# A change to a kernel

A Trainium2 kernel in Tile for eight cores. Each change is traced through the code before it is run; then its result is given, and at the end why.

## The inputs

From the reference program:

~~~python
D_MODEL = 1024
BATCH = 1
SEQ = 512
DEPTH = 1
CHUNK = 64
Q_BLOCK = 128
MEM_LEN = 256
HEAD_DIM = 64
BR_W = 512
N_BRANCH = 4
A_HEADS = BR_W // (2 * HEAD_DIM)
F_HEADS = BR_W // HEAD_DIM
CONV_W = BR_W
CONV_K = 31
SC_W = BR_W
SC_K = 3
IN_COLS = 3 * BR_W + (3 * BR_W + F_HEADS) + 2 * CONV_W + 3 * SC_W
X_HEADS = 4
X_HEAD_DIM = 128
X_W = X_HEADS * X_HEAD_DIM
D_FF = 2816
FFN_K = 3
EPS = 1e-6
kernel_name = "hybrid_parallel_gated_streaming_encoder"
_drawn_inputs = setup_float32
def setup_float32(seed: int = 0) -> dict:
    key = jax.random.key(0)
    ks = iter(jax.random.split(key, 48))
    L, D = DEPTH, D_MODEL
    def nrm(shape, scale):
        return jax.random.normal(next(ks), shape, jnp.float32) * scale
    def gain(shape):
        return 1.0 + nrm(shape, 0.05)
    return {
        "x": nrm((BATCH, SEQ, D), 1.0),
        "mem": nrm((BATCH, MEM_LEN, D), 1.0),
        "norm_mix_pre": gain((L, D)),
        "norm_mix_post": gain((L, D)),
        "w_in": nrm((L, D, IN_COLS), D ** -0.5),
        "b_fgt": 2.0 + nrm((L, F_HEADS), 0.1),
        "lam_q1": nrm((L, HEAD_DIM), 0.1),
        "lam_k1": nrm((L, HEAD_DIM), 0.1),
        "lam_q2": nrm((L, HEAD_DIM), 0.1),
        "lam_k2": nrm((L, HEAD_DIM), 0.1),
        "diff_norm": gain((L, 2 * HEAD_DIM)),
        "b_glu": nrm((L, 2 * CONV_W), 0.02),
        "conv_dw": nrm((L, CONV_K, CONV_W), CONV_K ** -0.5),
        "conv_dw_b": nrm((L, CONV_W), 0.02),
        "conv_ln_g": gain((L, CONV_W)),
        "conv_ln_b": nrm((L, CONV_W), 0.02),
        "sc_w": nrm((L, SC_K, SC_W), SC_K ** -0.5),
        "w_branch": nrm((L, N_BRANCH, BR_W, D), BR_W ** -0.5),
        "w_gate": nrm((L, D, N_BRANCH * D), D ** -0.5),
        "b_gate": nrm((L, N_BRANCH * D), 0.02),
        "w_out": nrm((L, D, D), D ** -0.5),
        "norm_x_pre": gain((L, D)),
        "norm_x_post": gain((L, D)),
        "norm_mem": gain((L, D)),
        "w_xq": nrm((L, D, X_W), D ** -0.5),
        "w_xkv": nrm((L, D, 2 * X_W), D ** -0.5),
        "w_xo": nrm((L, X_W, D), X_W ** -0.5),
        "norm_ffn_pre": gain((L, D)),
        "norm_ffn_post": gain((L, D)),
        "w_up": nrm((L, D, 2 * D_FF), D ** -0.5),
        "ffn_dw": nrm((L, FFN_K, 2 * D_FF), FFN_K ** -0.5),
        "ffn_dw_b": nrm((L, 2 * D_FF), 0.02),
        "w_down": nrm((L, D_FF, D), D_FF ** -0.5),
    }
def setup_float32(seed=0):
    import zlib
    import numpy as np
    out = dict(_drawn_inputs(seed))
    spreads = {}
    factors = {'b_fgt': 40.664,
     'lam_q1': 200.0,
     'lam_k2': 200.0,
     'b_glu': 7.569,
     'conv_dw_b': 4.499,
     'conv_ln_g': 2.99,
     'conv_ln_b': 8.0,
     'b_gate': 8.0,
     'ffn_dw_b': 4.171,
     'diff_norm': 3.879,
     'lam_k1': 8.0}
    for name, (base, spread) in spreads.items():
        noise = np.random.default_rng([zlib.crc32(name.encode()), seed]).standard_normal(out[name].shape)
        drawn = base * np.exp(spread * noise) if base else spread * noise
        out[name] = __import__('jax').numpy.asarray(drawn.astype(out[name].dtype))
    for name, factor in factors.items():
        out[name] = (out[name] * factor).astype(out[name].dtype)
    return out
def setup_inputs():
    return {k: jnp.asarray(v).astype(jnp.bfloat16) for k, v in setup_float32(0).items()}
~~~

## The kernel

This version passes the check below. Parts that the changes do not touch are left out, as marked.

~~~python
from concourse import mybir
import concourse.bass as bass
from concourse.libnrt import PhysicalAddress, logical_to_physical_core_id, get_dma_mask_from_physical
BF = mybir.dt.bfloat16
F32 = mybir.dt.float32
A = mybir.AluOpType
ACTF = mybir.ActivationFunctionType
AX = mybir.AxisListType
G = [list(range(8))]
EPS = 1e-6
SH = ("core_a", "core_b", "hbm")
def input_shard_spec():
    return {
        "w_branch": (None, None, None, SH),
        "w_xkv": (None, None, SH),
        "w_down": (None, SH, None),
        "conv_dw": (None, None, SH),
        "conv_dw_b": (None, SH),
        "conv_ln_g": (None, SH),
        "conv_ln_b": (None, SH),
        "sc_w": (None, None, SH),
    }
def kernel(tc, ins, outs):
    nc = tc.nc
    V, S, P, T, SY = nc.vector, nc.scalar, nc.gpsimd, nc.tensor, nc.sync
# ... lines 26 to 33 left out
    def after(i, j):
        tc.add_manual_dep(i.ins, j.ins.name, dep_sync, reason="pace")
    def order(i, j):
        tc.add_manual_dep(i.ins, j.ins.name, dep_order, reason="order")
    class Holder:
        def __init__(self, ins):
            self.ins = ins
    class Pinned:
        def __init__(self, eng):
            self.eng, self.last = eng, None
        def __getattr__(self, name):
            f = getattr(self.eng, name)
            def call(*a, **kw):
                i = f(*a, **kw)
                if self.last is not None:
                    order(i, self.last)
                self.last = i
                return i
            return call
    V, S, T, P = Pinned(nc.vector), Pinned(nc.scalar), Pinned(nc.tensor), Pinned(nc.gpsimd)
    ppid = nc.gpsimd.partition_id()
    from contextlib import ExitStack
    with ExitStack() as es:
        C = es.enter_context(tc.sbuf_pool(name="c", bufs=1))
        W = es.enter_context(tc.sbuf_pool(name="w", bufs=1))
        K = es.enter_context(tc.sbuf_pool(name="k", bufs=1))
        R = es.enter_context(tc.sbuf_pool(name="r", bufs=2))
        PM = es.enter_context(tc.psum_pool(name="pm", bufs=2))
        PA = es.enter_context(tc.psum_pool(name="pa", bufs=3))
        PT = es.enter_context(tc.psum_pool(name="pt", bufs=2))
        PS = es.enter_context(tc.psum_pool(name="ps", bufs=1))
        def mm(shape=(128, 512), dt=F32):
            return PM.tile(list(shape), dt, tag="mm", name="mm")
        def sc_(shape=(128, 512), dt=F32):
            return PA.tile(list(shape), dt, tag="sc", name="sc")
        def tp(shape=(128, 1024), dt=BF):
            return PT.tile(list(shape), dt, tag="tp", name="tp")
        def sm(shape=(128, 512), dt=F32):
            return PS.tile(list(shape), dt, tag="sm", name="sm")
        warm = C.tile([128, 512], BF, name="warm")
        V.memset(warm[:], 0.0)
        ident = C.tile([128, 128], BF, name="ident")
        P.memset(ident[:], 1.0)
        P.affine_select(out=ident[:], in_=ident[:], pattern=[[-1, 128]], compare_op=A.is_equal, fill=0.0, base=0, channel_multiplier=1)
        epsc = C.tile([128, 1], F32, name="epsc")
        V.memset(epsc[:], EPS)
        prow = C.tile([8, 128], BF, name="prow")
        V.memset(prow[:], 0.0)
        prow2 = C.tile([24, 128], BF, name="prow2")
        V.memset(prow2[:], 0.0)
        prow3 = C.tile([24, 128], BF, name="prow3")
        stall = K.tile([128, 8, 8], F32, name="stall")
        csall = K.tile([128, 8, 2, 256], BF, name="csall")
        afall = K.tile([128, 8, 512], BF, name="afall")
        xkvall = K.tile([128, 8, 256], BF, name="xkvall")
        mixT = K.tile([128, 8, 64], BF, name="mixT")
        hfall = [K.tile([128, 4, 8, 64], BF, name="hfall%d" % i) for i in range(2)]
        rsb = K.tile([128, 4, 2, 512], BF, name="rsb")
# ... lines 92 to 94 left out
        def send(sem, dst, src, acq, **kw):
            inc = cc.remote_dma_broadcast_einops(dst, src, remote_sem=cc.sems[sem], **kw)
            t = cc.last_trigger
            t_ins = getattr(t, "ins", t)
            if P.last is not None:
                tc.add_manual_dep(t_ins, P.last.ins.name, dep_order, reason="order")
            P.last = t if hasattr(t, "ins") else Holder(t)
            cc.wait_inc(cc.sems[sem], inc, acquire=[acq])
            return t
        xs = W.tile([128, 4, 1024], BF, name="xs", tag="w3")
        prow1 = C.tile([8, 128], BF, name="prow1")
# ... lines 106 to 108 left out
        wqkv = W.tile([128, 8, 386], BF, name="wqkv", tag="w1")
        w_in_r = w_in.rearrange("(k p) c -> p k c", p=128)
        base = (spid // 4) * 1536 + (spid % 4) * 128
        def load_qkv(i):
            SY.dma_start(out=wqkv[:, :, i * 128:(i + 1) * 128], in_=w_in_r[:, :, bass.ds(base + i * 512, 128)])
# ... lines 114 to 117 left out
        bft = C.tile([128, 2], BF, name="bft")
        SY.dma_start(out=bft[:], in_=ins["b_fgt"][:, bass.ds((spid % 4) * 2, 2)].to_broadcast([128, 2]))
        crow = C.tile([48, 64], BF, name="crow")
        SY.dma_start(out=crow[32:34, :], in_=ins["b_glu"][0].rearrange("(u c) -> u c", u=2)[:, bass.ds(spid * 64, 64)])
        wcs = W.tile([128, 8, 5, 64], BF, name="wcs")
        def load_cs(i):
            SY.dma_start(out=wcs[:, :, i, :], in_=w_in_r[:, :, bass.ds(spid * 64 + (3080 + i * 512), 64)])
# ... lines 125 to 129 left out
        wg = W.tile([128, 8, 4, 128], BF, name="wg", tag="w2")
# ... lines 131 to 134 left out
        ms = K.tile([128, 2, 1024], BF, name="ms")
        pace.append(SY.dma_start(out=ms[:], in_=mem.rearrange("(t p) d -> p t d", p=128)))
        wxkv = W.tile([128, 8, 128], BF, name="wxkv")
        pace.append(SY.dma_start(out=wxkv[:], in_=ins["w_xkv"][0].rearrange("(k p) c -> p k c", p=128)))
        wbr = ins["w_branch"][0]
        wb = W.tile([128, 2, 4, 128], BF, name="wb")
        wbcs = W.tile([128, 8, 128], BF, name="wbcs")
# ... lines 142 to 145 left out
        wo = W.tile([128, 8, 1024], BF, name="wo")
# ... lines 147 to 149 left out
        xo_ = K.tile([128, 512], BF, name="xo_")
# ... lines 151 to 153 left out
        for n in ("norm_mix_post", "norm_x_post", "norm_ffn_post"):
            gb[n] = C.tile([128, 512], BF, name="g_" + n)
            for h in range(2):
                SY.dma_start(out=gb[n][h * 64:(h + 1) * 64, :], in_=ins[n][:, h * 512:(h + 1) * 512].to_broadcast([64, 512]))
        wxq = W.tile([128, 8, 512], BF, name="wxq")
# ... lines 159 to 161 left out
        mask2 = C.tile([128, 2, 128], BF, name="mask2")
        V.memset(mask2[:], 0.0)
        V.memset(mask2[0:64, 0, 64:128], -1e30)
        P.affine_select(out=mask2[:, 1, :], in_=mask2[:, 1, :], pattern=[[-1, 128]], compare_op=A.is_ge, fill=-1e30, base=0, channel_multiplier=1)
        vm2 = C.tile([128, 2, 2, 128], BF, name="vm2")
# ... lines 167 to 169 left out
        ftab = C.tile([128, 2], F32, name="ftab")
        V.memset(ftab[:, 0:1], 0.0)
        V.memset(ftab[:, 1:2], 1.0)
        tri = C.tile([128, 512], F16, name="tri")
        P.memset(tri[:], 1.0)
        P.affine_select(out=tri[:, 0:128], in_=tri[:, 0:128], pattern=[[1, 128]], compare_op=A.is_ge, fill=0.0, base=0, channel_multiplier=-1)
        mhalf = C.tile([128, 4], F32, name="mhalf")
        P.memset(mhalf[:], -0.5)
        onef = C.tile([1, 128], F32, name="onef")
        P.memset(onef[:], 1.0)
        ones1k = C.tile([128, 128], F32, name="ones1k")
        P.memset(ones1k[:], 1.0 / 1024)
        P.dma_start(out=crow[0:31, :], in_=ins["conv_dw"][0])
        P.dma_start(out=crow[31:32, :], in_=ins["conv_dw_b"][:])
        P.dma_start(out=crow[34:35, :], in_=ins["conv_ln_g"][:])
        P.dma_start(out=crow[35:36, :], in_=ins["conv_ln_b"][:])
        P.dma_start(out=crow[36:39, :], in_=ins["sc_w"][0])
        lamt = C.tile([1, 4, 64], BF, name="lamt")
        for i, n in enumerate(("lam_q1", "lam_k1", "lam_q2", "lam_k2")):
            P.dma_start(out=lamt[:, i, :], in_=ins[n][:])
        P.dma_start(out=prow[4:5, :], in_=ins["diff_norm"][:])
        zt = [K.tile([128, 514], BF, name="z%d" % i) for i in range(4)]
# ... lines 192 to 194 left out
        mask = C.tile([128, 128], BF, name="mask")
        P.tensor_copy(mask[:].unsqueeze(1), mask2[:, bass.ds(vgrp, 1), :])
        isF = C.tile([128, 1], F32, name="isF")
        P.tensor_copy(isF[:], ftab[:, bass.ds(vgrp, 1)])
        vm = C.tile([128, 2, 128], BF, name="vm")
        P.tensor_copy(vm[:].unsqueeze(1), vm2[:, bass.ds(vgrp, 1), :, :])
        def keep_warm(n):
            pw = tp((128, 512), F32)
            for _ in range(n):
                T.matmul(pw[:], lhsT=warm[:, 0:128], rhs=warm[:], start=True, stop=True)
        def keep_warm_m(n):
            pw = sc_()
            for _ in range(n):
                T.matmul(pw[:], lhsT=warm[:, 0:128], rhs=warm[:], start=True, stop=True)
# ... lines 209 to 225 left out
        ss = C.tile([128, 4], F32, name="ss")
        rs = C.tile([128, 4], F32, name="rs")
        hT = W.tile([128, 8, 512], BF, name="hT", tag="w4")
        xn = K.tile([128, 4, 1024], BF, name="xn", tag="b1")
        qT = K.tile([128, 512], BF, name="qT")
        kT = K.tile([128, 512], BF, name="kT")
        v0 = K.tile([128, 4, 128], BF, name="v0")
        v1 = K.tile([128, 4, 128], BF, name="v1")
        fg = K.tile([128, 4, 2], F32, name="fg")
        gmix = C.tile([128, 8], F32, name="gmix")
        def rstd(dst, src, **kw):
            S.activation(dst, src, ACTF.Ln, bias=epsc[:], **kw)
            return S.activation(dst, dst, ACTF.Exp, scale=-0.5)
        def tt(t):
            return slice(t * 128, (t + 1) * 128)
        def square(t):
            sqj = R.tile([128, 1024], BF, name="sqj", tag="st%d" % (t % 2))
            if t % 2 == 0:
                S.activation(sqj[:], xs[:, t, :], ACTF.Square, accum_out=ss[:, t:t + 1])
            else:
                V.tensor_tensor_reduce(sqj[:], xs[:, t, :], xs[:, t, :], 1.0, 0.0, A.mult, A.add, ss[:, t:t + 1])
        def scale(t):
            rstd(rs[:, t:t + 1], ss[:, t:t + 1], scale=1.0 / 1024)
        def xnorm(t):
            V.tensor_scalar(xn[:, t, :], xs[:, t, :], rs[:, t:t + 1], None, A.mult)
        pts_ = {}
        def turn(t):
            pts_[t] = ab = [tp([128, 5, 128]), mm([128, 3, 128], BF)]
            for k in range(8):
                T.transpose(ab[k // 5][:, k % 5, :], xn[:, t, k * 128:(k + 1) * 128], ident[:])
        def evict(t):
            a, b = pts_[t]
            V.tensor_tensor(hT[:, 0:5, tt(t)], a[:], gmix[:, 0:5].unsqueeze(2).to_broadcast([128, 5, 128]), A.mult)
            for k in range(5, 8):
                S.activation(hT[:, k, tt(t)], b[:, k - 5, :], ACTF.Copy, scale=gmix[:, k:k + 1])
        pvs = {}
        def vproj(t):
            bb = t % 2
            if bb == 0:
                pvs[t // 2] = (sm, sc_)[t // 2]([128, 2, 130])
            for k in range(8):
                T.matmul(pvs[t // 2][:, bb, :], lhsT=hT[:, k, tt(t)], rhs=wqkv[:, k, 256:386], start=(k == 0), stop=(k == 7))
        def fget(b):
            V.tensor_copy(fg[:, 2 * b:2 * b + 2, :], pvs[b][:, :, 128:130])
        def vevict(b):
            V.tensor_tensor(v0[:, 2 * b:2 * b + 2, :], pvs[b][:, :, 0:128], vm[:, 0:1, :].to_broadcast([128, 2, 128]), A.mult)
            V.tensor_tensor(v1[:, 2 * b:2 * b + 2, :], pvs[b][:, :, 0:128], vm[:, 1:2, :].to_broadcast([128, 2, 128]), A.mult)
        pqk = [sc_(), sc_()]
        def qk(i, t0, t1):
            cols = slice(t0 * 128, t1 * 128)
            for k in range(8):
                T.matmul(pqk[i][:, cols], lhsT=wqkv[:, k, i * 128:(i + 1) * 128], rhs=hT[:, k, cols], start=(k == 0), stop=(k == 7),
                         skip_group_check=True)
        identf = C.tile([128, 128], F32, name="identf")
        V.tensor_copy(identf[:], ident[:])
        pairs = C.tile([128, 64], F32, name="pairs")
        V.tensor_tensor(pairs[:], identf[:, 0:64], identf[:, 64:128], A.add)
        pair = C.tile([128, 2, 64], F32, name="pair")
# ... lines 284 to 313 left out
        isA = C.tile([128, 1], F32, name="isA")
        V.tensor_scalar(isA[:], isF[:], -1.0, 1.0, A.mult, A.add)
        isF8 = C.tile([128, 1], F32, name="isF8")
        V.tensor_scalar(isF8[:], isF[:], -8.0, None, A.mult)
        expo = C.tile([128, 1], F32, name="expo")
        V.tensor_scalar(expo[:], isA[:], -0.5, None, A.mult)
        qk(0, 0, 4)
        f1 = C.tile([128, 4, 2], F32, name="f1")
        V.tensor_tensor(f1[:], fg[:], bft[:].unsqueeze(1).to_broadcast([128, 4, 2]), A.add)
        fa = C.tile([128, 4, 2], F32, name="fa")
        V.scalar_tensor_tensor(fa[:], f1[:], -1.0, f1[:], A.mult, A.max)
        fe = C.tile([128, 4, 2], F32, name="fe")
        S.activation(fe[:], fa[:], ACTF.Exp, scale=-1.0)
        fl = C.tile([128, 4, 2], F32, name="fl")
# ... lines 328 to 330 left out
        fhl = C.tile([128, 4, 2], F16, name="fhl")
        V.tensor_scalar(fhl[:], f1[:], isF8[:], 60000.0, A.mult, A.min)
        S.copy(qT[:], pqk[0][:])
        lp = C.tile([1, 2, 64], F32, name="lp")
        V.tensor_tensor(lp[:], lamt[:].rearrange("p (a b) c -> p a b c", b=2)[:, :, 0, :],
                        lamt[:].rearrange("p (a b) c -> p a b c", b=2)[:, :, 1, :], A.mult)
        lsum = C.tile([1, 2], F32, name="lsum")
        V.tensor_reduce(lsum[:], lp[:], AX.X, A.add)
        lex = C.tile([1, 2], F32, name="lex")
# ... lines 340 to 342 left out
        nlam = C.tile([1, 1], F32, name="nlam")
        V.tensor_tensor(nlam[:], lex[:, 1:2], lex[:, 0:1], A.subtract)
        V.tensor_scalar(nlam[:], nlam[:], -0.2, None, A.add)
        cb = K.tile([128, 2, 512], F32, name="cb")
# ... lines 347 to 353 left out
        S.activation(C.tile([128, 1], F32, name="dtanh")[:], epsc[:], ACTF.Tanh)
        S.copy(cb[:, 0, :], pcb[0][:])
        S.copy(cb[:, 1, :], pcb[1][:])
        afT = K.tile([128, 512], BF, name="afT")
        sct, pet, rst, avt, ybt = {}, {}, {}, {}, {}
        def a_scores(i):
            L = 128 * (i + 1)
            if i == 0:
                sct[8] = [sc_(), sc_()]
            if i < 2:
                sct[i] = sc = [t[:, i * 128:i * 128 + L] for t in sct[8]]
            else:
                sct[i] = sc = [sc_(), sc_()]
            for c in range(2):
                T.matmul(sc[c][:, 0:L], lhsT=qT[c * 64:(c + 1) * 64, i * 128:(i + 1) * 128], rhs=kT[c * 64:(c + 1) * 64, 0:L],
                         start=True, stop=False, skip_group_check=True)
            for c in range(2):
                T.matmul(sc[c][:, L - 128:L], lhsT=ident[:], rhs=mask[:], start=False, stop=True, skip_group_check=True)
        def a_exp(i):
            L = 128 * (i + 1)
            rst[i] = rsum = C.tile([128, 2], F32, name="rsum%d" % i)
            nmx = C.tile([128, 2], F32, name="nmx%d" % i)
            pet[i] = pe = R.tile([128, 2, 512], BF, name="pe")
            for c in range(2):
                st = R.tile([128, 512], F32, name="st%d" % c)
                V.tensor_tensor_reduce(st[:, 0:L], sct[i][c][:, 0:L], cb[:, c, 0:L], -0.125, 3e38, A.add, A.min, nmx[:, c:c + 1])
                S.activation(pe[:, c, 0:L], st[:, 0:L], ACTF.Exp, bias=nmx[:, c:c + 1], scale=-1.0, accum_out=rsum[:, c:c + 1])
        ptst = {}
        def a_turn(i):
            for c in range(2):
                ptp = tp([128, 4, 128])
                for j in range(i + 1):
                    T.transpose(ptp[:, j, :], pet[i][:, c, j * 128:(j + 1) * 128], ident[:])
                ptst[i, c] = pts = R.tile([128, 4, 128], BF, name="pts%d" % c)
                if c == 0:
                    V.tensor_copy(pts[:, 0:i + 1, :], ptp[:, 0:i + 1, :])
                else:
                    S.copy(pts[:, 0:i + 1, :], ptp[:, 0:i + 1, :])
        def a_values(i):
            avt[i] = av = (sc_ if i == 3 else sm)([128, 2, 128])
            for c in range(2):
                vv = (v0, v1)[c]
                for j in range(i + 1):
                    T.matmul(av[:, c, :], lhsT=ptst[i, c][:, j, :], rhs=vv[:, j, :], start=(j == 0), stop=(j == i))
        def a_norm(i):
            rsum, av = rst[i], avt[i]
            V.reciprocal(rsum[:], rsum[:])
            V.tensor_tensor(rsum[:, 1:2], rsum[:, 1:2], coef[:], A.mult)
            ya = C.tile([128, 128], F32, name="ya%d" % i)
            V.tensor_scalar(ya[:], av[:, 0, :], rsum[:, 0:1], None, A.mult)
            V.scalar_tensor_tensor(ya[:], av[:, 1, :], rsum[:, 1:2], ya[:], A.mult, A.add)
            ysq = C.tile([128, 128], F32, name="ysq%d" % i)
            yss = C.tile([128, 1], F32, name="yss%d" % i)
            V.tensor_tensor_reduce(ysq[:], ya[:], ya[:], 1.0 / 128, EPS, A.mult, A.add, yss[:])
            P.tensor_tensor(yss[:], yss[:], expo[:], A.pow)
            return ya, yss
        def a_scale(i, ya, yss):
            ybt[i] = yb = C.tile([128, 128], BF, name="yb%d" % i)
            P.tensor_scalar(yb[:], ya[:], yss[:], None, A.mult)
        def a_out(i):
            yt = tp([128, 128])
            T.transpose(yt[:], ybt[i][:], ident[:])
            S.activation(afT[:, i * 128:(i + 1) * 128], yt[:], ACTF.Copy, scale=geff[:])
        psg = mm([128, 2, 256])
        def c_in(i, ks=range(8)):
            for k in ks:
                for th in range(2):
                    T.matmul(psg[th * 64:(th + 1) * 64, i, :], lhsT=wcs[:, k, i, :], rhs=hT[:, k, th * 256:(th + 1) * 256],
                             start=(k == 0), stop=(k == 7), tile_position=(0, th * 64))
        a_scores(0)
        a_scores(1)
        a_exp(0)
        lps = tp([128, 1], F32)
        T.matmul(lps[:], lhsT=onef[:], rhs=nlam[:], start=True, stop=True)
        coeft = C.tile([128, 2], F32, name="coeft")
        V.memset(coeft[:], 1.0)
        V.tensor_copy(coeft[:, 0:1], lps[:])
        coef = C.tile([128, 1], F32, name="coef")
        P.tensor_copy(coef[:], coeft[:, bass.ds(vgrp, 1)])
        ccp = tp([128, 128])
        T.transpose(ccp[0:64, 0:39], crow[0:39, :], ident[0:39, 0:39])
        T.transpose(ccp[64:128, 0:39], crow[0:39, :], ident[0:39, 0:39], tile_position=(0, 64))
        ccol = C.tile([128, 39], F32, name="ccol")
        V.tensor_copy(ccol[:], ccp[:, 0:39])
        chalf = C.tile([128, 39], F32, name="chalf")
        V.tensor_scalar(chalf[:], ccol[:], 0.5, None, A.mult)
        cw = C.tile([128, 16], BF, name="cw")
# ... lines 441 to 443 left out
        id2 = C.tile([128, 64], BF, name="id2")
        V.tensor_copy(id2[:], pairs[:])
        dw2 = C.tile([128, 16, 64], BF, name="dw2")
        P.tensor_tensor(dw2[:], id2[:].unsqueeze(1).to_broadcast([128, 16, 64]), cw[:].unsqueeze(2).to_broadcast([128, 16, 64]), A.mult)
        cbias = C.tile([128, 1], F32, name="cbias")
        P.memset(cbias[64:128, :], 0.0)
        V.tensor_copy(cbias[0:64, :], ccol[0:64, 31:32])
        id2x = C.tile([128, 65], BF, name="id2x")
        V.memset(id2x[:, 64:65], 1.0)
# ... lines 453 to 458 left out
        pcol = C.tile([128, 5], F32, name="pcol")
        V.tensor_copy(pcol[:], pp2[:, 0:5])
        bgh = C.tile([128, 4], F32, name="bgh")
        V.tensor_scalar(bgh[:], pcol[:, 0:4], 0.5, None, A.mult)
        geff = C.tile([128, 1], F32, name="geff")
# ... lines 464 to 466 left out
        glu = K.tile([128, 256], BF, name="glu")
        gl = S.activation(glu[:], psg[:, 1, :], ACTF.Tanh, bias=chalf[:, 33:34], scale=0.5)
        a_turn(0)
        V.tensor_scalar(glu[:], glu[:], 1.0, None, A.add)
        u2 = K.tile([128, 542], BF, name="u2")
        P.memset(u2[0:64, 0:30], 0.0)
        P.memset(u2[64:128, 0:29], 0.0)
        P.memset(u2[64:128, 541:542], 0.0)
        V.scalar_tensor_tensor(u2[0:64, 30:286], psg[0:64, 0, :], ccol[0:64, 32:33], glu[0:64, :], A.add, A.mult)
        V.scalar_tensor_tensor(u2[64:128, 285:541], psg[64:128, 0, :], ccol[64:128, 32:33], glu[64:128, :], A.add, A.mult)
        V.tensor_copy(u2[64:128, 29:285], u2[0:64, 30:286])
        V.tensor_copy(u2[0:64, 286:542], u2[64:128, 285:541])
        w2 = K.tile([128, 258], BF, name="w2")
        P.memset(w2[0:64, 0:2], 0.0)
        for i, n in enumerate(("norm_mem", "norm_x_pre", "norm_ffn_pre")):
            P.dma_start(out=prow3[i * 8:i * 8 + 8, :], in_=ins[n][0].rearrange("(k p) -> k p", p=128))
        bup = ins["ffn_dw"][0]
        bub = ins["ffn_dw_b"][0]
        for gv in range(2):
            for kt in range(3):
                w = 128 if kt < 2 else 96
                P.dma_start(out=prow2[gv * 9 + kt * 3: gv * 9 + kt * 3 + 3, 0:w],
                             in_=bup[:, bass.ds(ppid * 352 + (gv * 2816 + kt * 128), w)])
                P.dma_start(out=prow2[18 + gv * 3 + kt: 19 + gv * 3 + kt, 0:w],
                             in_=bub.unsqueeze(0)[:, bass.ds(ppid * 352 + (gv * 2816 + kt * 128), w)])
        a_scores(2)
        pss = {}
        def s_in(i):
            if i == 2:
                pss[0] = mm([128, 2, 256])
            if i == 4:
                pss[1] = mm([128, 256])
            dst = pss[1][:] if i == 4 else pss[0][:, i - 2, :]
            for k in range(8):
                for th in range(2):
                    T.matmul(dst[th * 64:(th + 1) * 64, :], lhsT=wcs[:, k, i, :], rhs=hT[:, k, th * 256:(th + 1) * 256],
                             start=(k == 0), stop=(k == 7), tile_position=(0, th * 64))
        s_in(2)
        a_exp(2)
        a_values(0)
        a_turn(1)
        pc = mm()
        def c_dw(m0):
            for m in range(m0, m0 + 8):
                a = m % 2
                T.matmul(pc[a * 64:(a + 1) * 64, :], lhsT=dw2[:, m, :], rhs=u2[:, 2 * m:2 * m + 512],
                         start=(m < 2), stop=(m >= 14), tile_position=(0, a * 64))
        s_in(3)
        c_dw(0)
# ... lines 516 to 520 left out
        ycT = K.tile([128, 512], BF, name="ycT")
        S.activation(ycT[:], pc[:], ACTF.Identity, bias=cbias[:])
        a_turn(2)
        a_values(1)
# ... lines 525 to 529 left out
        for b in range(4):
            T.matmul(pyc[:, b, :], lhsT=ycT[:, b * 128:(b + 1) * 128], rhs=id2x[:], start=True, stop=True)
        ysqc = K.tile([128, 4, 64], F32, name="ysqc")
        S.activation(ysqc[:], pyc[:, :, 0:64], ACTF.Square)
        yv = K.tile([128, 4, 64], F32, name="yv")
        S.copy(yv[:], pyc[:, :, 0:64])
        y2 = a_norm(2)
        stm = C.tile([128, 2, 4], F32, name="stm")
        V.tensor_copy(stm[:, 0, :].unsqueeze(2), pyc[:, :, 64:65])
        V.tensor_reduce(stm[:, 1, :], ysqc[:], AX.X, A.add)
        send(0, stall[:], stm[:].rearrange("p a b -> p (a b)"), stall[:], repeat="R p f -> S p R f")
# ... lines 541 to 543 left out
        sxb = K.tile([128, 2, 256], BF, name="sxb")
        S.copy(sxb[:], pss[0][:])
        y3 = a_norm(3)
        a_scale(3, *y3)
        gate = K.tile([128, 4, 512], BF, name="gate")
        pgs = {}
        def g_mm(n, h):
            if h == 0:
                pgs[n] = sc_()
            for k in range(h * 4, h * 4 + 4):
                T.matmul(pgs[n][:], lhsT=wg[:, k, n, :], rhs=hT[:, k, :], start=(k == 0), stop=(k == 7))
        def g_ev(n):
            S.activation(gate[:, n, :], pgs[n][:], ACTF.Tanh, bias=bgh[:, n:n + 1], scale=0.5)
            V.tensor_scalar(gate[:, n, :], gate[:, n, :], 0.5, 0.5, A.mult, A.add)
        g_mm(0, 0)
# ... lines 559 to 565 left out
        stt = C.tile([128, 2, 4], F32, name="stt")
        V.tensor_reduce(stt[:].rearrange("p a b -> p (a b)"), stall[:].rearrange("p r s -> p s r"), AX.X, A.add)
        V.tensor_scalar(stt[:], stt[:], 1.0 / 512, None, A.mult)
        var = C.tile([128, 4], F32, name="var")
# ... lines 570 to 573 left out
        send(2, afall[:], afT[:], afall[:], repeat="R p f -> S p R f")
        V.tensor_tensor(w2[:, 2:258], pss[1][:], sxb[:, 0, :], A.mult)
        V.tensor_copy(w2[64:128, 0:2], w2[0:64, 256:258])
        yS = K.tile([128, 256], BF, name="yS")
        V.tensor_scalar(yS[:], w2[:, 2:258], ccol[:, 38:39], None, A.mult)
        V.scalar_tensor_tensor(yS[:], w2[:, 1:257], ccol[:, 37:38], yS[:], A.mult, A.add)
        V.scalar_tensor_tensor(yS[:], w2[:, 0:256], ccol[:, 36:37], yS[:], A.mult, A.add)
        V.tensor_tensor(yS[:], yS[:], sxb[:, 1, :], A.mult)
        send(1, csall[64:128], yS[:], csall[64:128], repeat="R (h c) t -> S c R h t", sizes={"h": 2})
        g_ev(0)
        mss = C.tile([128, 2], F32, name="mss")
        mT = K.tile([128, 8, 256], BF, name="mT")
        for t in range(2):
            sqj = R.tile([128, 1024], BF, name="sqj", tag="st%d" % (t % 2))
            S.activation(sqj[:], ms[:, t, :], ACTF.Square, accum_out=mss[:, t:t + 1])
        yn = K.tile([128, 4, 64], BF, name="yn")
# ... lines 590 to 593 left out
        for b in range(4):
            h = b // 2
            T.transpose(pyn[h * 64:(h + 1) * 64, b % 2, :], yn[:, b, :], ident[:], tile_position=(0, h * 64))
        dd = K.tile([128, 256], BF, name="dd")
        V.tensor_scalar(dd[:], pyn[:].rearrange("p a t -> p (a t)"), chalf[:, 34:35], chalf[:, 35:36], A.mult, A.add)
        tc_ = K.tile([128, 256], BF, name="tc_")
        ctanh = S.activation(tc_[:], dd[:], ACTF.Tanh)
        yC = K.tile([128, 256], BF, name="yC")
# ... lines 602 to 612 left out
        ncol = C.tile([128, 24], F32, name="ncol")
        V.tensor_copy(ncol[:], pp4[:])
        P.tensor_tensor(wxkv[:], wxkv[:], ncol[:, 0:8].unsqueeze(2).to_broadcast([128, 8, 128]), A.mult)
        for t in range(2):
            V.tensor_scalar(ms[:, t, :], ms[:, t, :], mss[:, t:t + 1], None, A.mult)
# ... lines 618 to 622 left out
        mix = K.tile([128, 512], BF, name="mix")
        prods = [R.tile([128, 512], BF, name="prc%d" % n, tag=t) for n, t in enumerate(("pe", "pe", "pts0", "pts0"))]
        for n in range(2):
            ps = sc_()
            for k in range(4):
                T.matmul(ps[:], lhsT=wb[:, n, k, :], rhs=afall[:, n * 4 + k, :], start=(k == 0), stop=(k == 3))
            V.tensor_tensor(prods[n][:], gate[:, n, :], ps[:], A.mult)
        V.tensor_tensor(prods[0][:], prods[0][:], prods[1][:], A.add)
        pcs = [[mm([128, 256]), sc_([128, 256])], [mm([128, 256]), sc_([128, 256])]]
        for a in range(2):
            for k in range(8):
                for n in range(2):
                    T.matmul(pcs[a][n][:], lhsT=wbcs[n * 64:(n + 1) * 64, k, :], rhs=csall[n * 64:(n + 1) * 64, k, a, :],
                             start=(k == 0), stop=(k == 7))
        for a in range(2):
            ts_ = slice(a * 256, (a + 1) * 256)
            if a == 0:
                S.copy(prods[2][:, ts_], pcs[a][0][:])
            S.copy(prods[3][:, ts_], pcs[a][1][:])
            V.tensor_tensor(prods[2][:, ts_], prods[2][:, ts_] if a == 0 else pcs[a][0][:], gate[:, 2, ts_], A.mult)
            V.tensor_tensor(prods[3][:, ts_], prods[3][:, ts_], gate[:, 3, ts_], A.mult)
            V.tensor_tensor(prods[0][:, ts_], prods[0][:, ts_], prods[2][:, ts_], A.add)
# ... lines 645 to 647 left out
        for t in range(2):
            pmt.append(tp([128, 8, 128]))
            for k in range(8):
                T.transpose(pmt[t][:, k, :], ms[:, t, k * 128:(k + 1) * 128], ident[:])
        S.copy(mT[:, :, 0:128], pmt[0][:])
        V.tensor_copy(mT[:, :, 128:256], pmt[1][:])
        pp3 = tp([128, 24])
        T.transpose(pp3[:], prow2[:], ident[0:24, 0:24])
        fcol = C.tile([128, 24], F32, name="fcol")
        V.tensor_copy(fcol[:], pp3[:])
        px = sc_([128, 256])
        for k in range(8):
            T.matmul(px[:], lhsT=wxkv[:, k, :], rhs=mT[:, k, :], start=(k == 0), stop=(k == 7))
        xkvm = K.tile([128, 256], BF, name="xkvm")
        xkv_op = S.copy(xkvm[:], px[:])
        send(4, xkvall[:], xkvm[:], xkvall[:], repeat="R p f -> S p R f")
        wxo = W.tile([128, 4, 1024], BF, name="wxo", tag="w3")
# ... lines 665 to 668 left out
        wd = W.tile([128, 3, 1024], BF, name="wd", tag="w1")
        wdn = ins["w_down"][0]
        pace.append(SY.dma_start(out=wd[:, 0:2, :], in_=wdn[0:256].rearrange("(k p) c -> p k c", p=128)))
        pace.append(SY.dma_start(out=wd[0:96, 2, :], in_=wdn[256:352]))
        wu = W.tile([128, 8, 2, 352], BF, name="wu", tag="w4")
        wu_r = w_up.rearrange("(k p) c -> p k c", p=128)
        for gv in range(2):
            for k in range(2):
                pace.append(ld := SY.dma_start(out=wu[:, 4 * k:4 * k + 4, gv, :], in_=wu_r[:, 4 * k:4 * k + 4, bass.ds(spid * 352 + gv * 2816, 352)]))
                after(ld, xkv_op)
        for a, b in zip(pace, pace[3:]):
            after(b, a)
        s16 = C.tile([128, 16], F32, name="s16")
        V.tensor_reduce(s16[:], identf[:].rearrange("p (r j) -> p j r", j=16), AX.X, A.add)
        sel = C.tile([128, 4, 64], BF, name="sel")
        V.memset(sel[:], 0.0)
        for m in range(4):
            V.tensor_copy(sel[:, m, m * 16:(m + 1) * 16], s16[:])
        pairf = pair[:].rearrange("p a c -> p (a c)")
        def gain_b(c0):
            return ncol[:, c0:c0 + 8].rearrange("p (h j) -> p j h", h=2).unsqueeze(3).to_broadcast([128, 4, 2, 64])
        def diag(nm, *rs_):
            d = C.tile([128, 128], BF, name="dg" + nm)
            V.tensor_scalar(d[:], ident[:], rs_[0], rs_[1] if len(rs_) > 1 else None, A.mult, A.mult) if len(rs_) > 1 else V.tensor_scalar(d[:], ident[:], rs_[0], None, A.mult)
            return d
        def turn_add(pt, src, d, first, last):
            for j in range(4):
                T.matmul(pt[:, j], lhsT=src[:, j * 128:(j + 1) * 128], rhs=d[:], start=first and j == 0, stop=last, skip_group_check=True)
        sqs = R.tile([128, 512], BF, name="sqs", tag="pts1")
        def sumsq(src, nm):
            s1 = C.tile([128, 1], F32, name="ns1" + nm)
            S.activation(sqs[:], src, ACTF.Square, accum_out=s1[:])
            return s1
        def hs(c):
            return slice(c * 256, (c + 1) * 256)
        py = [mm([128, 256]), sc_([128, 256])]
        for c in range(2):
            for k in range(8):
                for h in range(2):
                    T.matmul(py[c][h * 64:(h + 1) * 64, :], lhsT=mixT[:, k, :], rhs=wo[:, k, h * 512 + c * 256:h * 512 + c * 256 + 256],
                             start=(k == 0), stop=(k == 7), tile_position=(0, h * 64))
        s1a = C.tile([128, 2], F32, name="s1a")
        yga = K.tile([128, 512], BF, name="yga")
# ... lines 712 to 714 left out
        pta = tp([128, 4, 128], F32)
        turn_add(pta, xo_, ident, True, False)
        p1a = sm([128, 1])
        for c in range(2):
            T.matmul(p1a[:], lhsT=pairf, rhs=s1a[:, c:c + 1], start=(c == 0), stop=(c == 1))
        r1a = C.tile([128, 1], F32, name="r1a")
        rstd(r1a[:], p1a[:])
        d1a = diag("a", r1a[:])
        turn_add(pta, yga, d1a, False, True)
        hxT = K.tile([128, 2, 4, 64], BF, name="hxT")
        for h in range(2):
            V.tensor_tensor(hxT[:, h], pta[:].rearrange("p j (h t) -> p h j t", h=2)[:, h],
                            ncol[:, 8 + h * 4:12 + h * 4].unsqueeze(2).to_broadcast([128, 4, 64]), A.mult)
        x1b = K.tile([128, 512], BF, name="x1b")
        V.scalar_tensor_tensor(x1b[:], yga[:], r1a[:], xo_[:], A.mult, A.add)
        sq2 = R.tile([128, 512], BF, name="sq2", tag="pts1")
        s1b = C.tile([128, 1], F32, name="s1b")
        V.tensor_tensor_reduce(sq2[:], x1b[:], x1b[:], 1.0, 0.0, A.mult, A.add, s1b[:])
        xv = K.tile([128, 2, 512], BF, name="xv")
        def xv_turn(mb):
            pt = sc_([128, 4, 128], BF)
            for h in range(4):
                T.transpose(pt[:, h, :], xkvall[:, 4 + h, mb * 128:(mb + 1) * 128], ident[:])
            S.copy(xv[:, mb, :], pt[:].rearrange("p h c -> p (h c)"))
        xv_turn(0)
        xv_turn(1)
        pq = mm([128, 4, 64])
        for kh in range(2):
            for h in range(4):
                for k in range(kh * 4, kh * 4 + 4):
                    T.matmul(pq[:, h, :], lhsT=wxq[:, k, h * 128:(h + 1) * 128], rhs=hxT[:, kh, k % 4, :],
                             start=(k == 0 and h == 0), stop=(k == 7), skip_group_check=True)
        xq = K.tile([128, 4, 64], BF, name="xq")
        S.mul(xq[:], pq[:], 128.0 ** -0.5)
        psx = [mm([128, 256]), sc_([128, 256])]
        for hp in range(2):
            for e in range(2):
                T.matmul(psx[hp][e * 64:(e + 1) * 64, :], lhsT=xq[:, hp * 2 + e, :], rhs=xkvall[:, hp * 2 + e, :],
                         start=True, stop=True, tile_position=(0, e * 64))
        p1b = sm([128, 1])
        T.matmul(p1b[:], lhsT=pairf, rhs=s1b[:], start=True, stop=True)
        xnm = C.tile([128, 2], F32, name="xnm")
        for hp in range(2):
            V.tensor_reduce(xnm[:, hp:hp + 1], psx[hp][:], AX.X, A.max, negate=True)
        r2 = C.tile([128, 1], F32, name="r2")
        rstd(r2[:], p1b[:])
        V.tensor_scalar(xnm[:], xnm[:], r2[:], None, A.mult)
        m1 = C.tile([128, 2], F32, name="m1")
# ... lines 763 to 765 left out
        xp = K.tile([128, 2, 256], BF, name="xp")
        xsum = C.tile([128, 2], F32, name="xsum")
        for hp in range(2):
            S.activation(xp[:, hp, :], psx[hp][:], ACTF.Exp, bias=xnm[:, hp:hp + 1], scale=r2[:], accum_out=xsum[:, hp:hp + 1])
        xpT = K.tile([128, 2, 2, 128], BF, name="xpT")
        dx, ptx = [], []
# ... lines 772 to 774 left out
        for hp in range(2):
            ptx.append(tp([128, 2, 128], F32))
            for mb in range(2):
                T.matmul(ptx[hp][:, mb, :], lhsT=xp[:, hp, mb * 128:(mb + 1) * 128], rhs=dx[hp][:], start=True, stop=True)
        S.copy(xpT[:, 0], ptx[0][:])
        V.tensor_copy(xpT[:, 1], ptx[1][:])
        x1 = K.tile([128, 512], F32, name="x1", tag="cb")
        V.scalar_tensor_tensor(x1[:], yga[:], r1a[:], xo_[:], A.mult, A.add)
        keep_warm_m(1)
        pox = mm([128, 4, 64])
        for h in range(4):
            for mb in range(2):
                T.matmul(pox[:, h, :], lhsT=xv[:, mb, h * 128:(h + 1) * 128], rhs=xpT[:, h // 2, mb, (h % 2) * 64:(h % 2) * 64 + 64],
                         start=(mb == 0), stop=(mb == 1))
        oxT = K.tile([128, 4, 64], BF, name="oxT")
        S.copy(oxT[:], pox[:])
        pxo = [sc_([128, 256]), sc_([128, 256])]
        for c in range(2):
            for k in range(4):
                for h in range(2):
                    T.matmul(pxo[c][h * 64:(h + 1) * 64, :], lhsT=oxT[:, k, :], rhs=wxo[:, k, h * 512 + c * 256:h * 512 + c * 256 + 256],
                             start=(k == 0), stop=(k == 3), tile_position=(0, h * 64))
        sa = C.tile([128, 2], F32, name="sa")
        sbc = C.tile([128, 2, 2], F32, name="sbc")
        ygc = K.tile([128, 512], BF, name="ygc")
        sq2 = R.tile([128, 512], BF, name="sq2", tag="pts1")
        def yg_(c):
            V.tensor_tensor(ygc[:, hs(c)], pxo[c][:], gb["norm_x_post"][:, hs(c)], A.mult)
        def dot_(c):
            V.tensor_tensor_reduce(sq2[:, hs(c)], ygc[:, hs(c)], x1b[:, hs(c)], 2.0, 0.0, A.mult, A.add, sbc[:, 0, c:c + 1])
# ... lines 805 to 815 left out
        r1c = C.tile([128, 1], F32, name="r1c")
        S.activation(r1c[:], p1c[:], ACTF.Ln, bias=epsc[:])
        S.activation(r1c[:], r1c[:], ACTF.Exp, scale=-0.5)
        bc = mm([128, 2, 2])
        T.matmul(bc[:], lhsT=pairf, rhs=sbc[:], start=True, stop=True)
        bcs = C.tile([128, 2], F32, name="bcs")
        V.tensor_reduce(bcs[:], bc[:], AX.X, A.add)
        keep_warm_m(3)
        msq = C.tile([128, 1], F32, name="msq")
        V.scalar_tensor_tensor(msq[:], bcs[:, 1:2], r1c[:], bcs[:, 0:1], A.mult, A.add)
        V.scalar_tensor_tensor(msq[:], msq[:], r1c[:], m1[:, 1:2], A.mult, A.max)
        x2b = K.tile([128, 512], BF, name="x2b")
        V.scalar_tensor_tensor(x2b[:], ygc[:], r1c[:], x1b[:], A.mult, A.add)
        r2c = C.tile([128, 1], F32, name="r2c")
        S.activation(r2c[:], msq[:], ACTF.Ln, bias=m1[:, 0:1])
        lastexp = S.activation(r2c[:], r2c[:], ACTF.Exp, scale=-0.5)
        d2 = diag("d2", r2c[:])
        ptd = tp([128, 4, 128], F32)
        turn_add(ptd, x2b, d2, True, True)
        hfn = K.tile([128, 8, 64], BF, name="hfn")
        for h in range(2):
            V.tensor_tensor(hfn[:, h * 4:h * 4 + 4, :], ptd[:].rearrange("p j (h t) -> p h j t", h=2)[:, h],
                            ncol[:, 16 + h * 4:20 + h * 4].unsqueeze(2).to_broadcast([128, 4, 64]), A.mult)
            send((6, 10)[h], hfall[h][:], hfn[:, h * 4:h * 4 + 4], hfall[h][:], repeat="R p k t -> S p k R t")
        keep_warm_m(7)
        x2 = K.tile([128, 512], F32, name="x2", tag="gate")
        V.scalar_tensor_tensor(x2[:], ygc[:], r1c[:], x1[:], A.mult, A.add)
        junk = C.tile([128, 1], F32, name="junk")
        S.activation(junk[:], epsc[:], ACTF.Silu)
        act = K.tile([128, 3, 512], BF, name="act")
        for kt in range(3):
            w = 128 if kt < 2 else 96
            uu = []
            pu = [sc_(), mm()]
            def up(gv, kh):
                for k in range(kh * 4, kh * 4 + 4):
                    T.matmul(pu[gv][0:w, :], lhsT=wu[:, k, gv, kt * 128:kt * 128 + w], rhs=hfall[kh][:, k % 4].rearrange("p r t -> p (r t)"),
                             start=(k == 0), stop=(k == 7))
            for gv, kh in ((0, 0), (1, 0), (0, 1), (1, 1)) if kt == 0 else ((0, 0), (0, 1), (1, 0), (1, 1)):
                up(gv, kh)
            for gv in range(2):
                ps = pu[gv]
                c0 = gv * 9 + kt * 3
                cbias = 18 + gv * 3 + kt
                z = zt[(kt % 2) * 2 + gv]
                u = R.tile([128, 512], BF, name="u%d" % gv, tag=("pe", "pts0")[gv])
                S.copy(z[0:w, 2:514], ps[0:w, :])
                S.activation(u[0:w, :], ps[0:w, :], ACTF.Identity, bias=fcol[0:w, cbias:cbias + 1], scale=fcol[0:w, c0 + 2:c0 + 3])
                V.scalar_tensor_tensor(u[0:w, :], z[0:w, 1:513], fcol[0:w, c0 + 1:c0 + 2], u[0:w, :], A.mult, A.add)
                V.scalar_tensor_tensor(u[0:w, :], z[0:w, 0:512], fcol[0:w, c0:c0 + 1], u[0:w, :], A.mult, A.add)
                uu.append(u)
            sg = R.tile([128, 512], BF, name="sg", tag="pts1")
            lastsilu = S.activation(sg[0:w, :], uu[0][0:w, :], ACTF.Silu)
            V.tensor_tensor(act[0:w, kt, :].rearrange("p (m s j) -> p s m j", s=8, m=4),
                            sg[0:w, :].rearrange("p (s m j) -> p s m j", s=8, m=4),
                            uu[1][0:w, :].rearrange("p (s m j) -> p s m j", s=8, m=4), A.mult)
        S.preload_act_table_set("natural_log_exp_and_others")
        dn = K.tile([128, 4, 2, 512], BF, name="dn", tag="b1")
        def tpf():
            return tp((128, 512), F32)
        pd = {}
        hm = [(h, m) for m in range(4) for h in range(2)]
        pool = dict(zip(hm, (tpf, tpf, sm, sc_, mm, sc_, mm, sc_)))
        def down(h, m):
            pd[h, m] = pool[h, m]()
            for kt in range(2):
                T.matmul(pd[h, m][:], lhsT=act[:, kt, m * 128:(m + 1) * 128], rhs=wd[:, kt, h * 512:(h + 1) * 512], start=(kt == 0), stop=False)
        for h, m in hm[:7]:
            down(h, m)
        for h, m in hm:
            if (h, m) == hm[2]:
                down(*hm[7])
            T.matmul(pd[h, m][:], lhsT=act[0:96, 2, m * 128:(m + 1) * 128], rhs=wd[0:96, 2, h * 512:(h + 1) * 512], start=False, stop=True)
            if h == 0:
                S.copy(dn[:, m, h, :], pd[h, m][:])
            else:
                V.tensor_copy(dn[:, m, h, :], pd[h, m][:])
                if m in (0, 1, 2, 3):
                    a, b = {0: (0, 1), 1: (1, 2), 2: (2, 3), 3: (3, 4)}[m]
                    send((7, 13, 14, 15)[m], rsb[:, a:b], dn[:, a:b], rsb[:, a:b], rearrange="R (S j) m h c -> S (R j) m h c", sizes={"S": 8})
        outv = out[0].rearrange("(r t) (h c) -> h t r c", r=8, h=2)
        fins = []
        for g in range(2):
            pf = [(mm, sc_)[g]([128, 256]) for _ in range(2)]
            for m in (2 * g, 2 * g + 1):
                for c in range(2):
                    for h in range(2):
                        T.matmul(pf[c][h * 64:(h + 1) * 64, :], lhsT=sel[:, m, :], rhs=rsb[:, m, h, c * 256:(c + 1) * 256],
                                 start=(m == 2 * g), stop=(m == 2 * g + 1), tile_position=(0, h * 64))
            s1e = C.tile([128, 2], F32, name="s1e%d" % g)
            yge = K.tile([128, 512], F32, name="yge%d" % g, tag=("ms", "mT")[g])
            def yg_e(c):
                V.tensor_tensor(yge[:, hs(c)], pf[c][:], gb["norm_ffn_post"][:, hs(c)], A.mult)
# ... lines 909 to 915 left out
            r1e = C.tile([128, 1], F32, name="r1e%d" % g)
            rstd(r1e[:], p1e[:])
            fin = K.tile([128, 512], BF, name="fin%d" % g)
# ... lines 919 to 923 left out
~~~

## The check

Each version is built for the chip and then run in the instruction-level simulator with its race detector on. The run must end, and the outputs must be finite and agree with the reference within bounds. A version can fail by a data race, a semaphore race, a deadlock, NaN or inf, wrong values, a read of memory that it has not written, or a refusal by the build. The simulator fills memory that was never written with NaN and refuses most reads of bytes that still belong to an earlier tile. Tile gives a tile its slot at its first write; tiles of one tag take their slots in the order in which the code first writes them, while other ready work may be reordered; a deadlock over slots is found when the kernel is built.

## Change 1, to the kernel above

~~~diff
--- before.py
+++ after.py
@@ -483,12 +483,15 @@
         bup = ins["ffn_dw"][0]
         bub = ins["ffn_dw_b"][0]
         for gv in range(2):
-            for kt in range(3):
-                w = 128 if kt < 2 else 96
-                P.dma_start(out=prow2[gv * 9 + kt * 3: gv * 9 + kt * 3 + 3, 0:w],
-                             in_=bup[:, bass.ds(ppid * 352 + (gv * 2816 + kt * 128), w)])
-                P.dma_start(out=prow2[18 + gv * 3 + kt: 19 + gv * 3 + kt, 0:w],
-                             in_=bub.unsqueeze(0)[:, bass.ds(ppid * 352 + (gv * 2816 + kt * 128), w)])
+            off = ppid * 352 + gv * 2816
+            for kt in range(2):
+                P.dma_start(out=prow2[gv * 9 + kt * 3: gv * 9 + kt * 3 + 3, :], in_=bup[:, bass.ds(off + kt * 128, 128)])
+            P.dma_start(out=prow2[18 + gv * 3:20 + gv * 3, :], in_=bub[bass.ds(off, 256)].rearrange("(k c) -> k c", k=2))
+        bup2 = bup.rearrange("r (g c) -> r g c", g=2)
+        bub2 = bub.unsqueeze(0).rearrange("r (g c) -> r g c", g=2)
+        for row, c0, w, o in ((0, 256, 64, 0), (1, 320, 32, 0), (1, 320, 32, 64)):
+            P.dma_start(out=prow2[6 + row * 9:9 + row * 9, o:o + 2 * w].rearrange("r (g c) -> r g c", g=2), in_=bup2[:, :, bass.ds(ppid * 352 + c0, w)])
+            P.dma_start(out=prow2[20 + row * 3:21 + row * 3, o:o + 2 * w].rearrange("r (g c) -> r g c", g=2), in_=bub2[:, :, bass.ds(ppid * 352 + c0, w)])
         a_scores(2)
         pss = {}
         def s_in(i):
@@ -843,32 +846,56 @@
         junk = C.tile([128, 1], F32, name="junk")
         S.activation(junk[:], epsc[:], ACTF.Silu)
         act = K.tile([128, 3, 512], BF, name="act")
-        for kt in range(3):
-            w = 128 if kt < 2 else 96
+        zB = K.tile([128, 258], BF, name="zB")
+        V.memset(zB[0:64, 0:2], 0.0)
+        def hf_(k):
+            return hfall[k // 4][:, k % 4].rearrange("p r t -> p (r t)")
+        def taps(u, z, n, c0, bias, ps):
+            S.activation(u[:], ps, ACTF.Identity, bias=fcol[:, bias:bias + 1], scale=fcol[:, c0 + 2:c0 + 3])
+            V.scalar_tensor_tensor(u[:], z[:, 1:1 + n], fcol[:, c0 + 1:c0 + 2], u[:], A.mult, A.add)
+            V.scalar_tensor_tensor(u[:], z[:, 0:n], fcol[:, c0:c0 + 1], u[:], A.mult, A.add)
+        def perm(o, s):
+            return o.rearrange("p (m s j) -> p s m j", s=8, m=4)[:, s]
+        def tok(t, n):
+            return t.rearrange("p (s m j) -> p s m j", s=n, m=4)
+        psA, psB = sc_(), mm([128, 258])
+        for kh in range(2):
+            for k in range(kh * 4, kh * 4 + 4):
+                T.matmul(psA[:], lhsT=wu[:, k, :, 256:320], rhs=hf_(k), start=(k == 0), stop=(k == 7))
+            for k in range(kh * 4, kh * 4 + 4):
+                T.matmul(psB[0:64, 2:258], lhsT=wu[:, k, :, 320:352], rhs=hf_(k)[:, 0:256], start=(k == 0), stop=(k == 7), tile_position=(0, 0))
+                T.matmul(psB[64:128, :], lhsT=wu[:, k, :, 320:352], rhs=hf_(k)[:, 254:512], start=(k == 0), stop=(k == 7), tile_position=(0, 64))
+        zA = zt[0]
+        uA = R.tile([128, 512], BF, name="uA", tag="pe")
+        S.copy(zA[:, 2:514], psA[:])
+        taps(uA, zA, 512, 6, 20, psA[:])
+        uB = R.tile([128, 256], BF, name="uB", tag="pts0")
+        S.copy(zB[0:64, 2:258], psB[0:64, 2:258])
+        S.copy(zB[64:128, :], psB[64:128, :])
+        taps(uB, zB, 256, 15, 23, psB[:, 2:258])
+        sgA = R.tile([128, 512], BF, name="sgA", tag="pts1")
+        S.activation(sgA[64:128, :], uA[0:64, :], ACTF.Silu)
+        V.tensor_tensor(perm(act[0:64, 2, :], slice(0, 8)), tok(sgA[64:128, :], 8), tok(uA[64:128, :], 8), A.mult)
+        sgB = K.tile([128, 256], BF, name="sgB")
+        for g in range(2):
+            S.activation(sgB[g * 64 + 32:g * 64 + 64, :], uB[g * 64:g * 64 + 32, :], ACTF.Silu)
+        for g in range(2):
+            V.tensor_tensor(perm(act[64:96, 2, :], slice(g * 4, g * 4 + 4)), tok(sgB[g * 64 + 32:g * 64 + 64, :], 4), tok(uB[g * 64 + 32:g * 64 + 64, :], 4), A.mult)
+        for kt in range(2):
             uu = []
             pu = [sc_(), mm()]
-            def up(gv, kh):
-                for k in range(kh * 4, kh * 4 + 4):
-                    T.matmul(pu[gv][0:w, :], lhsT=wu[:, k, gv, kt * 128:kt * 128 + w], rhs=hfall[kh][:, k % 4].rearrange("p r t -> p (r t)"),
-                             start=(k == 0), stop=(k == 7))
-            for gv, kh in ((0, 0), (1, 0), (0, 1), (1, 1)) if kt == 0 else ((0, 0), (0, 1), (1, 0), (1, 1)):
-                up(gv, kh)
             for gv in range(2):
-                ps = pu[gv]
-                c0 = gv * 9 + kt * 3
-                cbias = 18 + gv * 3 + kt
-                z = zt[(kt % 2) * 2 + gv]
+                for k in range(8):
+                    T.matmul(pu[gv][:], lhsT=wu[:, k, gv, kt * 128:kt * 128 + 128], rhs=hf_(k), start=(k == 0), stop=(k == 7))
+            for gv in range(2):
+                z = zt[((kt + 1) % 2) * 2 + gv]
                 u = R.tile([128, 512], BF, name="u%d" % gv, tag=("pe", "pts0")[gv])
-                S.copy(z[0:w, 2:514], ps[0:w, :])
-                S.activation(u[0:w, :], ps[0:w, :], ACTF.Identity, bias=fcol[0:w, cbias:cbias + 1], scale=fcol[0:w, c0 + 2:c0 + 3])
-                V.scalar_tensor_tensor(u[0:w, :], z[0:w, 1:513], fcol[0:w, c0 + 1:c0 + 2], u[0:w, :], A.mult, A.add)
-                V.scalar_tensor_tensor(u[0:w, :], z[0:w, 0:512], fcol[0:w, c0:c0 + 1], u[0:w, :], A.mult, A.add)
+                S.copy(z[:, 2:514], pu[gv][:])
+                taps(u, z, 512, gv * 9 + kt * 3, 18 + gv * 3 + kt, pu[gv][:])
                 uu.append(u)
             sg = R.tile([128, 512], BF, name="sg", tag="pts1")
-            lastsilu = S.activation(sg[0:w, :], uu[0][0:w, :], ACTF.Silu)
-            V.tensor_tensor(act[0:w, kt, :].rearrange("p (m s j) -> p s m j", s=8, m=4),
-                            sg[0:w, :].rearrange("p (s m j) -> p s m j", s=8, m=4),
-                            uu[1][0:w, :].rearrange("p (s m j) -> p s m j", s=8, m=4), A.mult)
+            S.activation(sg[:], uu[0][:], ACTF.Silu)
+            V.tensor_tensor(perm(act[:, kt, :], slice(0, 8)), tok(sg[:], 8), tok(uu[1][:], 8), A.mult)
         S.preload_act_table_set("natural_log_exp_and_others")
         dn = K.tile([128, 4, 2, 512], BF, name="dn", tag="b1")
         def tpf():
@@ -878,14 +905,14 @@
         pool = dict(zip(hm, (tpf, tpf, sm, sc_, mm, sc_, mm, sc_)))
         def down(h, m):
             pd[h, m] = pool[h, m]()
-            for kt in range(2):
-                T.matmul(pd[h, m][:], lhsT=act[:, kt, m * 128:(m + 1) * 128], rhs=wd[:, kt, h * 512:(h + 1) * 512], start=(kt == 0), stop=False)
+            for kt, w in ((2, 96), (0, 128)):
+                T.matmul(pd[h, m][:], lhsT=act[0:w, kt, m * 128:(m + 1) * 128], rhs=wd[0:w, kt, h * 512:(h + 1) * 512], start=(kt == 2), stop=False)
         for h, m in hm[:7]:
             down(h, m)
         for h, m in hm:
-            if (h, m) == hm[2]:
+            if (h, m) == hm[4]:
                 down(*hm[7])
-            T.matmul(pd[h, m][:], lhsT=act[0:96, 2, m * 128:(m + 1) * 128], rhs=wd[0:96, 2, h * 512:(h + 1) * 512], start=False, stop=True)
+            T.matmul(pd[h, m][:], lhsT=act[:, 1, m * 128:(m + 1) * 128], rhs=wd[:, 1, h * 512:(h + 1) * 512], start=False, stop=True)
             if h == 0:
                 S.copy(dn[:, m, h, :], pd[h, m][:])
             else:
~~~

### Trace

1. Hunks in order.
 - Hunk 1: the twelve `P.dma_start` calls into `prow2` [24,128] are replaced by two per-`gv` tap loads, one two-row bias load per `gv`, and six packed loads through `bup2`/`bub2`.
 - Hunk 2a: new tile `zB` [128,258] and helpers `hf_`, `taps`, `perm`, `tok`.
 - Hunk 2b: `psA` (tag sc) and `psB` (tag mm) hold the packed tail of the up projection. `uA`/`uB`/`sgA` sit on tags pe/pts0/pts1, `sgB` is new in K, and `act[0:96, 2, :]` is written from cross-partition reads.
 - Hunk 2c: the `kt` loop shrinks to two trips with the `zt` index shifted. `up` and `lastsilu` go.
 - Hunk 3: `down` contracts kt 2, then 0. The closing matmul uses kt 1, and `down(*hm[7])` moves from `hm[2]` to `hm[4]`.

2. Do the loads fill `prow2` correctly? For gv=0, rows 0:3 and 3:6 receive taps for channels off+0..127 and off+128..255. For gv=1 these are rows 9:12 and 12:15. The bias rows are 18:20 and 21:23, from `bub[bass.ds(off, 256)]` split k=2. The packed loop's first trip is (0,256,64,0): rows 6:9, columns 0:128, with gate channels 256..319 in 0:64 and value channels in 64:128; its bias goes to row 20. The middle trip (1,320,32,0) fills rows 15:18, columns 0:64; the last has o=64 and fills columns 64:128; the bias is row 23. All 24 rows by 128 columns are covered once. No byte is written by two DMAs, so their completion order does not matter. The largest index is 2816+7*352+351=5631, inside 5632.

3. Are these access patterns legal? Dim 0 of every destination is the partition, and g and c step inside a row. The split `"r (g c) -> r g c"` steps w elements, within 128. That meets the Trainium skill's SBUF page, which takes partitions from dim 0 alone. The source slice `bup2[:, :, bass.ds(...)]` keeps c contiguous. Rearranging `bub` after a dynamic slice splits only a static 256, so the offset is untouched. `ppid` comes from the gpsimd engine, which issues these DMAs. Legal as far as the printed lines show.

4. Does the coefficient layout match the matmul rows? `lhsT=wu[:, k, :, 256:320]` has free shape [2,64], so output row = gv*64+c: gate on 0..63, value on 64..127. That is row 6's layout, and `taps(uA, zA, 512, 6, 20, ...)` uses columns 6,7,8 and 20. For `320:352` the row is gv*32+c, placed once at 0:64 and once at 64:128, matching rows 15..17 and 23 given as `15, 23`. The stationary operand has 128 or 64 columns in two free dimensions with unit inner step. No printed constraint refuses that. `wu` loads fill every k, gv and channel.

5. Can the two groups in `psB` disturb each other? The first writes `psB[0:64, 2:258]` with N=256; the second `psB[64:128, :]` with N=258 from `hf_(k)[:, 254:512]`. Both start at k=0 and stay open together in one bank. The PSUM page gives the zero region as bank times written quadrants: quadrants 0-1 against 2-3. The clears are disjoint. Width 258*4=1032 bytes fits a 2 KiB bank. Both halves use row tile 0 with column tiles 0 and 64, so the different-row-tile conflict does not arise. `psA` has another bank.

6. Is the unwritten corner `psB[0:64, 0:2]` read? The first copy reads `psB[0:64, 2:258]`, the second reads rows 64:128 whole, and the activation takes `psB[:, 2:258]`. The corner is never read. `zB[0:64, 0:2]` comes from the new memset; `zB[64:128, 0:2]` holds tokens 254 and 255 from the second copy. So `z[:, 0:n]` and `z[:, 1:1+n]` with n=256 give t-2 and t-1 for both halves, including token 256. Closed by the 254 start.

7. `zt` padding: `zA = zt[0]`; kt=0 uses `zt[2]`, `zt[3]`; kt=1 uses `zt[0]`, `zt[1]`. The padding writes of `zt` are left out (lines 192 to 194). The old loop read columns 0:2 of all four tiles on 128 partitions at kt 0 and 1, so this needs no byte the old one did not read. `zt[0]` is rewritten at kt=1 after `taps` on A, a tile-tracked write after read.

8. Cross-partition activation: `sgA[64:128, :]` from `uA[0:64, :]`, `sgB[32:64]` from `uB[0:32]`, `sgB[96:128]` from `uB[64:96]`. Starts are quadrant multiples, and widths 64 at 64 and 32 at 32 or 96 stay in range. The multiply reads both inputs at the same start (64; 32; 96), avoiding the VectorE page's two-quadrant case; only its output shifts, to 0 or 64. ScalarE moving partitions by whole quadrants: the Trainium skill does not say outright. Each operand carries its own start address, so nothing printed forbids it. Slight doubt remains.

9. Is `act[:, 2]` in the right order? Output column is m*128+s*16+j, token is s*64+m*16+j. For A, s runs 0..7. For B, g=0 fills s 0..3 from tokens 0..255, and g=1 fills s 4..7 from 256..511. `tok(..., 4)` has shape [32,4,4,16], equal to the `perm` slice. Rows 0..63 are channels 256..319 and 64..95 are 320..351, matching `wd[0:96, 2, :]` loaded from `wdn[256:352]`. Rows 96..127 are neither written nor read.

10. PSUM slots: tag sc (3) sees psA, pu0(0), pu0(1), then hm[3], hm[5], hm[7]. Tag mm (2) sees psB, pu1(0), pu1(1), then hm[4], hm[6]. hm[6] waits for pu1(1), read by ScalarE's copy and activation with no later TensorE need. hm[7] takes pu0(1)'s slot, likewise already evicted. The move to hm[4] precedes hm[7]'s closing matmul. No cycle.

11. Accumulation in `down`: the first matmul is kt=2 with `start=(kt == 2)`, then kt=0, then kt=1 with stop. Each group owns its bank; weights 96, 128, 128 rows cover 352. The sum is complete.

12. R tags: pe gets uA, u0, u0; pts0 uB, u1, u1; pts1 sgA, sg, sg, with two slots each. On pe and pts0 the third waits for the first, whose readers (the Silu activations and the A and B multiplies among them) precede it in the code. No loop. New K bytes are 516+512, small; a total cannot be formed. The removed name `lastsilu` has no printed later use.

13. Weighing: every index, layout and slot closes. The riskiest new access is the `psB`/`zB` halo, closed by `hf_(k)[:, 254:512]` with the memset of `zB[0:64, 0:2]`. Residual risks are builder acceptance of the two-dimensional `lhsT` and the shifted activation. The forecast is a pass.

Verdict before the run: it passes the check (chance of passing: 84 in 100).

### Result

The version was refused by the build.

~~~text
AssertionError: matmul: the stationary operand (lhsT) lowers to [[5632, 128], [352, 2], [1, 64]], which must be a [K, M] pattern with exactly one free dimension (got 3 dims including the partition dim); slice or rearrange lhsT so its free dims merge (the compiler back end: "RHS AP can only have one free dimension")
~~~

## Trying a fix

The message refuses a stationary operand with two free dimensions. `wu` is [128, 8, 2, 352], so one partition holds 5632 elements and the gate and value channels of one k lie 352 apart. `lhsT=wu[:, k, :, 256:320]` therefore lowers to [352, 2], [1, 64]; a step of 352 after 64 elements cannot merge. The added line that opens `psA` sets it off, and both `psB` lines with `320:352` repeat it as [352, 2], [1, 32]. A repair that keeps the packed matmuls has to put the gate and value tails side by side. Flattening `wu` to 704 columns and loading the pieces in that order costs no bytes and keeps every packed matmul: main gate 0:256, main value 256:512, tail A 512:640, tail B 640:704. A packed copy would need space and an engine; separate matmuls would undo the packing.

~~~diff
--- before.py
+++ after.py
@@ -674,10 +674,11 @@
         pace.append(SY.dma_start(out=wd[:, 0:2, :], in_=wdn[0:256].rearrange("(k p) c -> p k c", p=128)))
         pace.append(SY.dma_start(out=wd[0:96, 2, :], in_=wdn[256:352]))
-        wu = W.tile([128, 8, 2, 352], BF, name="wu", tag="w4")
+        wu = W.tile([128, 8, 704], BF, name="wu", tag="w4")
         wu_r = w_up.rearrange("(k p) c -> p k c", p=128)
         for gv in range(2):
-            for k in range(2):
-                pace.append(ld := SY.dma_start(out=wu[:, 4 * k:4 * k + 4, gv, :], in_=wu_r[:, 4 * k:4 * k + 4, bass.ds(spid * 352 + gv * 2816, 352)]))
-                after(ld, xkv_op)
+            for d0, c0, w in ((512 + gv * 64, 256, 64), (640 + gv * 32, 320, 32), (gv * 256, 0, 256)):
+                for k in range(2):
+                    pace.append(ld := SY.dma_start(out=wu[:, 4 * k:4 * k + 4, d0:d0 + w], in_=wu_r[:, 4 * k:4 * k + 4, bass.ds(spid * 352 + (gv * 2816 + c0), w)]))
+                    after(ld, xkv_op)
         for a, b in zip(pace, pace[3:]):
             after(b, a)
@@ -862,8 +863,8 @@
         for kh in range(2):
             for k in range(kh * 4, kh * 4 + 4):
-                T.matmul(psA[:], lhsT=wu[:, k, :, 256:320], rhs=hf_(k), start=(k == 0), stop=(k == 7))
+                T.matmul(psA[:], lhsT=wu[:, k, 512:640], rhs=hf_(k), start=(k == 0), stop=(k == 7))
             for k in range(kh * 4, kh * 4 + 4):
-                T.matmul(psB[0:64, 2:258], lhsT=wu[:, k, :, 320:352], rhs=hf_(k)[:, 0:256], start=(k == 0), stop=(k == 7), tile_position=(0, 0))
-                T.matmul(psB[64:128, :], lhsT=wu[:, k, :, 320:352], rhs=hf_(k)[:, 254:512], start=(k == 0), stop=(k == 7), tile_position=(0, 64))
+                T.matmul(psB[0:64, 2:258], lhsT=wu[:, k, 640:704], rhs=hf_(k)[:, 0:256], start=(k == 0), stop=(k == 7), tile_position=(0, 0))
+                T.matmul(psB[64:128, :], lhsT=wu[:, k, 640:704], rhs=hf_(k)[:, 254:512], start=(k == 0), stop=(k == 7), tile_position=(0, 64))
         zA = zt[0]
         uA = R.tile([128, 512], BF, name="uA", tag="pe")
@@ -887,5 +888,5 @@
             for gv in range(2):
                 for k in range(8):
-                    T.matmul(pu[gv][:], lhsT=wu[:, k, gv, kt * 128:kt * 128 + 128], rhs=hf_(k), start=(k == 0), stop=(k == 7))
+                    T.matmul(pu[gv][:], lhsT=wu[:, k, gv * 256 + kt * 128:gv * 256 + kt * 128 + 128], rhs=hf_(k), start=(k == 0), stop=(k == 7))
             for gv in range(2):
                 z = zt[((kt + 1) % 2) * 2 + gv]
~~~

Every `lhsT` from `wu` is now one run of 128 or 64 columns, in the order that `fcol` expects. The twelve loads fill all 704 columns of all eight k once, and the tile keeps its size, so slot `w4` is unchanged. New risks are eight more DMAs in the `pace` chain with more dynamic offsets, and faults that the refusal hid: the shifted Silu outputs, the uneven halves of `psB`, and the space for `zB` and `sgB`. They are judged moderate, and a pass is expected. Chance of passing: 79 in 100.

The patched version passed the check.

The run confirms that the flattened `wu` builds, and that the shifted Silu outputs, the uneven halves of `psB` and the space for `zB` and `sgB` pass the check; the patched version was not run on a chip. The patch cures the fault for the check and keeps every packed matmul. It gives up the four loads of 352-column runs for twelve with runs of 256, 64 or 32 columns.

## Why change 1 failed

The rule that decides the case: outside DoubleRow, a stationary operand is a [K, M] pattern with one free dimension, as the build's message says, and two of more than one element each merge only where the outer step equals the inner step times the inner count. Before the change, `wu[:, k, gv, kt * 128:kt * 128 + w]` fixed `gv` and so left a single run.

On a chip. The build refuses this version, so no program exists and nothing reaches a chip.

The trace in hindsight. Step 4 went wrong. It described the operand as "128 or 64 columns in two free dimensions with unit inner step", then went on with "No printed constraint refuses that". It took the absence of a rule as permission and never wrote out the lowered pattern. The printed code gave a warning short of proof: each printed `lhsT` in the kernel before the change, such as `hT[:, k, tt(t)]` or `sel[:, m, :]`, lowers to one run.

Step 13 listed the two-dimensional `lhsT` as a residual risk, yet the forecast was still a pass at 84. Its statement that every layout closes did not hold for that operand, and it ranked the `psB`/`zB` halo, which the patched version keeps, as the riskiest new access. The counts in steps 2, 5, 6, 9 and 10 hold. The shifted activation doubted in step 8 remains in the patched version, so the check does accept it.

To carry over. When a change slices a weight tile across two axes to pack a matmul's `lhsT`, write out its lowered steps and counts: outside DoubleRow the free dims must merge into one, which fails when the outer step differs from the inner step times the inner count.
